# A change to a kernel

A Trainium2 kernel in Tile. Each change is traced through the code before it is run; then its result is given, and at the end why.

## The inputs

From the reference program:

~~~python
D_MODEL = 1024
BATCH = 1
SEQ = 256
DEPTH = 1
GRID_W = 64
CTX_LEN = 256
MIX_WIDTH = D_MODEL
ML_HEADS = 4
ML_WIDTH = MIX_WIDTH // 2
ML_V_DIM = ML_WIDTH // ML_HEADS
ML_QK_DIM = ML_V_DIM // 2
HG_WIDTH = MIX_WIDTH - ML_WIDTH
HG_EXPAND = 128
HG_HEADS = HG_WIDTH // HG_EXPAND
CHUNK = 64
CONV_K = 3
N_EXPERTS = 32
TOP_K = 4
D_EXPERT = D_MODEL
SWIGLU_LIMIT = 7.0
SWIGLU_ALPHA = 1.702
MOE_BLOCK = 256
EPS = 1e-6
IN_SPLITS = (2 * ML_HEADS * ML_QK_DIM, ML_WIDTH, ML_WIDTH, 4 * ML_HEADS, 2 * HG_WIDTH, HG_WIDTH, HG_WIDTH, HG_WIDTH)
IN_WIDTH = sum(IN_SPLITS)
kernel_name = 'hybrid_mlstm_hgrn2_moe_dit'
_drawn_inputs = setup_inputs
def setup_inputs(seed: int = 0) -> dict:
    key = jax.random.key(seed)
    ks = jax.random.split(key, 28)
    nrm = lambda k, shape, scale: jax.random.normal(k, shape, jnp.float32) * scale
    D = D_MODEL
    mlstm_gate_b = jnp.concatenate([
        nrm(ks[9], (DEPTH, 2, ML_HEADS), 0.1),
        jnp.linspace(3.0, 6.0, ML_HEADS) + nrm(ks[10], (DEPTH, 2, ML_HEADS), 0.1)], axis=1)
    return {
        'x': nrm(ks[0], (BATCH, SEQ, D), 1.0),
        'c': nrm(ks[1], (BATCH, D), 1.0),
        'ctx': nrm(ks[2], (BATCH, CTX_LEN, D), 1.0),
        'c_ctx': nrm(ks[3], (D,), 1.0),
        'w_ada': nrm(ks[4], (DEPTH, D, 6 * D), 0.5 * D ** -0.5),
        'b_ada': nrm(ks[5], (DEPTH, 6 * D), 0.02),
        'norm1_g': 1.0 + nrm(ks[6], (DEPTH, D), 0.02),
        'w_in': nrm(ks[7], (DEPTH, D, IN_WIDTH), D ** -0.5),
        'mlstm_conv': nrm(ks[8], (DEPTH, CONV_K, CONV_K, 2 * ML_HEADS * ML_QK_DIM), 1.0 / CONV_K),
        'mlstm_gate_b': mlstm_gate_b,
        'mlstm_norm_g': 1.0 + nrm(ks[11], (DEPTH, ML_WIDTH), 0.02),
        'hgrn_conv': nrm(ks[12], (DEPTH, CONV_K, CONV_K, 2 * HG_WIDTH), 1.0 / CONV_K),
        'hgrn_f_b': 1.0 + nrm(ks[13], (DEPTH, 2, HG_WIDTH), 0.5),
        'hgrn_lb_raw': nrm(ks[14], (DEPTH, HG_WIDTH), 0.5),
        'hgrn_norm_g': 1.0 + nrm(ks[15], (DEPTH, HG_WIDTH), 0.02),
        'w_out': nrm(ks[16], (DEPTH, MIX_WIDTH, D), MIX_WIDTH ** -0.5),
        'norm2_g': 1.0 + nrm(ks[17], (DEPTH, D), 0.02),
        'router_w': nrm(ks[18], (DEPTH, D, N_EXPERTS), D ** -0.5),
        'router_b': nrm(ks[19], (DEPTH, N_EXPERTS), 0.01),
        'w_gu': nrm(ks[20], (DEPTH, N_EXPERTS, D, 2 * D_EXPERT), D ** -0.5),
        'b_gu': nrm(ks[21], (DEPTH, N_EXPERTS, 2 * D_EXPERT), 0.02),
        'w_down': nrm(ks[22], (DEPTH, N_EXPERTS, D_EXPERT, D), D_EXPERT ** -0.5),
        'b_down': nrm(ks[23], (DEPTH, N_EXPERTS, D), 0.02),
        'final_g': 1.0 + nrm(ks[24], (D,), 0.02),
    }
def setup_inputs(seed=0):
    import zlib
    import numpy as np
    out = dict(_drawn_inputs(seed))
    spreads = {}
    factors = {'norm1_g': 5.671,
     'mlstm_norm_g': 200.0,
     'hgrn_f_b': 4.803,
     'hgrn_norm_g': 22.686,
     'router_b': 32.696,
     'b_gu': 64.0,
     'b_down': 200.0,
     'final_g': 22.297,
     'c_ctx': 4.8,
     'mlstm_conv': 2.745,
     'norm2_g': 30.024}
    for name, (base, spread) in spreads.items():
        noise = np.random.default_rng([zlib.crc32(name.encode()), seed]).standard_normal(out[name].shape)
        drawn = base * np.exp(spread * noise) if base else spread * noise
        out[name] = __import__('jax').numpy.asarray(drawn.astype(out[name].dtype))
    for name, factor in factors.items():
        out[name] = (out[name] * factor).astype(out[name].dtype)
    return out
~~~

## The kernel

This version passes the check below. Parts that the changes do not touch are left out, as marked.

~~~python
from contextlib import ExitStack
import numpy as np
import concourse.bass as bass
import concourse.tile as tile
from concourse import mybir
from concourse._compat import with_exitstack
FT = mybir.dt.float32
FR = mybir.dt.float32r
BF = mybir.dt.bfloat16
I32 = mybir.dt.int32
U8 = mybir.dt.uint8
AF = mybir.ActivationFunctionType
OP = mybir.AluOpType
AX = mybir.AxisListType
EPS = 1e-6
D = 1024
T = 256
NE = 32
CAP = 64
@with_exitstack
def tile_hybrid_backbone(
    ctx: ExitStack, tc: tile.TileContext,
# ... lines 23 to 29 stand in the diff
    act = nc.scalar.activation
    dve = nc.vector
    PSUM = bass.MemoryType.PSUM
    def dump(name, ap):
        if dbg is not None and name in dbg:
            nc.gpsimd.dma_start(dbg[name], ap)
    def bcast(src, n):
        return bass.AP(tensor=src.tensor, offset=src.offset, ap=[[0, 128], [1, n]])
    consts = ctx.enter_context(tc.tile_pool(name="consts", bufs=1))
    ring = ctx.enter_context(tc.tile_pool(name="ring", bufs=NR))
    split = ctx.enter_context(tc.tile_pool(name="split", bufs=SP))
    keep = ctx.enter_context(tc.tile_pool(name="keep", bufs=1))
    ident = consts.tile([128, 128], FT)
    jp = consts.tile([128, 128], I32)
    nc.gpsimd.iota(jp, pattern=[[1, 128]], base=0, channel_multiplier=-1)
    dve.tensor_scalar(ident, jp, 0.0, None, op0=OP.is_equal)
    ones = consts.tile([128, 128], FT)
    dve.memset(ones, 1.0)
    one_c = consts.tile([128, 1], FT)
    dve.memset(one_c, 1.0)
    fold2 = consts.tile([128, CAP], FT)
    dve.tensor_add(fold2, ident[:, :CAP], ident[:, CAP:])
    tri = consts.tile([128, 128], FT)
    dve.tensor_scalar(tri, jp, 0.0, None, op0=OP.is_gt)
# ... lines 54 to 56 left out
    sel = keep.tile([128, 2, NE], FT)
    gate = keep.tile([128, 2, NE], FT)
# ... lines 59 to 63 left out
    def evac(o, i):
        evac_i[0] += 1
        if evac_i[0] % 4:
            act(o, i, AF.Copy)
        else:
            dve.tensor_copy(o, i)
    splits = [0, None, 0, PRI]
    def halves(src):
        i = splits[0] % (SP + splits[2])
        splits[0] += 1
        p = split if i < SP else splits[1]
        wh = p.tile([128, 1024], FR, name="wh")
        wl = p.tile([128, 1024], FR, name="wl")
        with tc.high_priority(min(splits[3], tc.cur_priority)):
            act(wh, src, AF.Copy)
            dve.tensor_sub(wl, src, wh.bitcast(FT))
        return wh, wl
    def rsqrt(o, ssq, n, pool):
        v, w, t = [pool.tile(list(o.shape), FT, name=f"rs{i}", bufs=2) for i in range(3)]
        dve.tensor_scalar(v, ssq, 1.0 / n, EPS, op0=OP.mult, op1=OP.add)
        dve.tensor_scalar(t.bitcast(I32), v.bitcast(I32), 1, None, op0=OP.logical_shift_right)
        dve.tensor_scalar(w, v, -0.5, None, op0=OP.mult)
        dve.tensor_scalar(o.bitcast(I32), t.bitcast(I32), -1.0, float(0x5F3759DF), op0=OP.mult, op1=OP.add)
        for _ in range(3):
            if o.shape[-1] == 1 and len(o.shape) == 2:
                dve.scalar_tensor_tensor(t, o, w, o, op0=OP.mult, op1=OP.mult)
# ... lines 90 to 92 left out
            dve.scalar_tensor_tensor(o, t, 1.5, o, op0=OP.add, op1=OP.mult)
    rings = [None, 0]
    loaded = [0]
    def load_rows(w, r0, nr, c0, ncol):
        i = loaded[0] % (NR + rings[1])
        loaded[0] += 1
        t = (ring if i < NR else rings[0]).tile([128, 2048], FT, name="w")
        v = t.rearrange("p (a f) -> p a f", a=nr)
        nc.sync.dma_start(v, w[r0:r0 + 128 * nr, c0:c0 + ncol].rearrange("(a p) f -> p a f", p=128))
        return v
    front = ExitStack()
# ... lines 104 to 110 stand in the diff
    aacc = [fo.tile([128, D], FT, name=f"aacc{i}") for i in range(3)]
    hss = fo.tile([128, 2, 8], FT, name="hss")
    hr = fo.tile([128, 2, 8], FT, name="hr")
# ... lines 114 to 124 stand in the diff
    hl = ph.tile([128, 8, 512], FR, name="hl")
    front_x = ExitStack()
    px = front_x.enter_context(tc.tile_pool(name="px", bufs=1, side="right"))
    stc = fc.tile([16, 128], FT, name="stc")
    nc.scalar.dma_start(stc[0:8], c[0].rearrange("(b p) -> b p", p=128))
    nc.scalar.dma_start(stc[8:16], c_ctx.rearrange("(b p) -> b p", p=128))
    xin = px.tile([128, 4, D], FT, name="xin")
    wa = [load_rows(w_ada[0], 0, 2, 0, D)]
    nc.sync.dma_start(xin[:, 2:4], x[0].rearrange("(a p) d -> p a d", p=128))
    wa.append(load_rows(w_ada[0], 256, 2, 0, D))
# ... lines 135 to 140 left out
    col = {}
    def stage(name, src, j=0):
        nonlocal r
        n = src.shape[0]
        nc.gpsimd.dma_start(st[r:r + n, j, :], src)
        col[name] = r
        r += n
    stage("ba", b_ada[0, 0:2048].rearrange("(b p) -> b p", p=128))
    stage("g1n", norm1_g[0].rearrange("(b p) -> b p", p=128))
    stage("fb", hg_f_b[0].rearrange("a (b p) -> (a b) p", p=128))
    stage("lb", hg_lb[0].rearrange("(b p) -> b p", p=128))
# ... lines 152 to 157 stand in the diff
        nc.gpsimd.dma_start(gb[32 * g:32 * g + 4, :], ml_gate_b[0, g].rearrange("(h o) -> h o", o=1))
    ptr = bank()
    nc.tensor.transpose(ptr[:, 0:16], stc, ident[0:16, 0:16])
    silc = fc.tile([128, 16], FT, name="silc")
    act(silc, ptr[:, 0:16], AF.Sigmoid)
    dve.tensor_mul(silc, silc, ptr[:, 0:16])
    silr = fc.tile([128, 8, 4], FR, name="silr")
    silv = silc.rearrange("p (w k) -> p k w", w=2)
# ... lines 166 to 168 left out
    dve.tensor_add(fold4, ident[0:4, 0:2], ident[0:4, 2:4])
    ss = fc.tile([128, 4], FT, name="ss")
    r1 = fc.tile([128, 4], FT, name="r1")
    hT = px.tile([128, 8, 512], FT, name="hT")
    for g in (1, 0):
        for a in (2 * g, 2 * g + 1):
            act(hT[:, 2 * a:2 * a + 2].rearrange("p k t -> p (k t)"), xin[:, a], AF.Square, accum_out=ss[:, a:a + 1])
        rsqrt(r1[:, 2 * g:2 * g + 2], ss[:, 2 * g:2 * g + 2], D, fc)
# ... lines 177 to 183 stand in the diff
    ptr = bank()
    nc.tensor.transpose(ptr[:, 0:128], st[:, 0, :], ident)
    nc.tensor.transpose(ptr[:, 128:256], st[:, 1, :], ident)
    cols = fc.tile([128, 256], FT, name="cols")
    dve.tensor_copy(cols, ptr[:, :256])
    hc0 = 128 + col["hc"]
    wgh = px.tile([128, 8, 128], FR, name="wgh")
    wgl = px.tile([128, 8, 128], FR, name="wgl")
# ... lines 192 to 198 left out
    pa = [pj.tile([128, 512], FT, name="pj") for _ in range(4)]
    for g in range(2):
        for q in range(4):
            w = wa.pop(0) if wa else load_rows(w_ada[0], 256 * q, 2, g * D, D)
            for i in range(2):
                k = 2 * q + i
                wh, wl = halves(w[:, i])
                for n in range(2):
                    s = slice(n * 512, (n + 1) * 512)
                    mm(pa[2 * g + n][0:4, :], silr[:, k], wh[:, s], start=(k == 0), stop=False)
                    mm(pa[2 * g + n][0:4, :], silr[:, k], wl[:, s], start=False, stop=(k == 7))
    arow = px.tile([4, 2048], FT, name="arow")
    for n in range(4):
        (act(arow[:, n * 512:(n + 1) * 512], pa[n][0:4, :], AF.Copy) if n % 2 else
# ... lines 213 to 225 left out
    def proj_cols(c0, t0s, parts=None):
        ps = [pj.tile([128, 512], FT, name="pj") for _ in t0s]
        w = None if parts else load_rows(w_in[0], 0, 8, c0, 256)
        for i in range(2):
            wh, wl = parts[i] if parts else halves(w[:, 4 * i:4 * i + 4, :].rearrange("p a f -> p (a f)"))
# ... lines 231 to 239 left out
    def proj_tok(c0, tiles):
        ps = [pj.tile([128, 512], FT, name="pj") for _ in range(len(tiles) // 2)]
        w = load_rows(w_in[0], 0, 8, c0, 256)
        for i in range(2):
            wh, wl = halves(w[:, 4 * i:4 * i + 4, :].rearrange("p a f -> p (a f)"))
# ... lines 245 to 254 left out
    def conv_silu(ps, t0, taps, dst=None, scale=1.0):
# ... lines 256 to 259 left out
        pl = pre[:, 256:].rearrange("p (r c) -> p r c", c=64)
        al = ac[:, 256:].rearrange("p (r c) -> p r c", c=64)
        for i in range(3):
            for j in range(3):
# ... lines 264 to 266 left out
                co, ci, m = max(0, 1 - j), max(0, j - 1), 64 - abs(j - 1)
# ... lines 268 to 273 left out
        dst = ac[:, t0:] if dst is None else dst
# ... lines 275 to 277 left out
    for k in range(8):
# ... lines 279 to 282 left out
        last_hl = dve.tensor_sub(hl[:, k], hm, hh[:, k].bitcast(FT))
# ... lines 284 to 286 left out
    lbc = cols[:, col["lb"]:col["lb"] + 4]
    dve.tensor_sub(lbw, lbc, lbc)
    act(lbw, lbw, AF.Exp)
    dve.reciprocal(lb1, lbw)
    dve.tensor_mul(lbw, lbw, lb1)
    dve.tensor_sub(lb0, lbw, lbw)
    dve.tensor_scalar(lb1, lb0, -1.0, 1.0, op0=OP.mult, op1=OP.add)
# ... lines 294 to 303 left out
    for k in range(8):
        mm(pg, wgh[:, k], hh[:, k], start=(k == 0), stop=False)
        mm(pg, wgh[:, k], hl[:, k], start=False, stop=False)
        mm(pg, wgl[:, k], hh[:, k], start=False, stop=(k == 7))
    front_x.close()
    def rev(ap):
        return ap.rearrange("p (a t) -> p a t", a=2)[:, :, ::-1]
    fs = ExitStack()
    cp = fs.enter_context(tc.tile_pool(name="cp", bufs=1, reuse_waits="tile"))
    fw = fs.enter_context(tc.tile_pool(name="fw", bufs=2, reuse_waits="tile"))
    nc.gpsimd.memset(mv[:, :, :, 128:130], 1.0)
# ... lines 315 to 321 stand in the diff
    M_, mT = MM[0:R, 0, 0:256], MM[0:R, 1, 0:256]
    nc.gpsimd.memset(ig, 0.0)
    nc.gpsimd.memset(fg, 0.0)
    act(ig[0:4], pg[0:4], AF.Identity, bias=gb[0:4])
    act(ig[32:36].rearrange("p (a t) -> p a t", a=2), rev(pg[32:36]), AF.Identity, bias=gb[32:36])
    act(fg[0:4], pg[64:68], AF.Identity, bias=gb[64:68])
    act(fg[32:36].rearrange("p (a t) -> p a t", a=2), rev(pg[96:100]), AF.Identity, bias=gb[96:100])
    dump("ig", ig)
    dump("fg", fg)
    act(t0_, fg, AF.Abs)
    act(t0_, t0_, AF.Exp, scale=-1.0)
    act(t0_, t0_, AF.Ln, bias=one_c[:R])
    dve.scalar_tensor_tensor(fg, fg, 0.0, t0_, op0=OP.min, op1=OP.subtract)
# ... lines 335 to 337 left out
    dve.tensor_tensor_scan(F_, blk, fg, 0.0, op0=OP.mult, op1=OP.add)
    dve.tensor_sub(u_, ig, F_)
    umax = fc.tile([R, 4], FT, name="umax")
    dve.tensor_reduce(umax, u_.rearrange("p (b t) -> p b t", b=4), axis=AX.X, op=OP.max)
    gtot = fc.tile([R, 4], FT, name="gtot")
    dve.tensor_copy(gtot, F_[:, 127:512:128])
    mst = fc.tile([R, 4], FT, name="mst")
    dve.memset(mst, 0.0)
    for b in range(3):
        dve.scalar_tensor_tensor(mst[:, b + 1:b + 2], mst[:, b:b + 1], umax[:, b:b + 1], gtot[:, b:b + 1],
                                 op0=OP.max, op1=OP.add)
    for i in range(2):
        s = slice(256 + 128 * i, 384 + 128 * i)
        dve.tensor_tensor_scan(M_[:, 128 * i:128 * (i + 1)], u_[:, s], u_[:, s], mst[:, 2 + i:3 + i],
                               op0=OP.max, op1=OP.max)
    gs = fc.tile([R, 8], FT, name="gs")
# ... lines 354 to 356 left out
    dve.tensor_scalar(gs[:, 3:6], gs[:, 0:3], gtot[:, 2:3], None, op0=OP.add)
# ... lines 358 to 360 left out
    for a, b, sg in ((0, 4, 1), (32, 36, -1)):
        dve.tensor_tensor(BB[a:b, 0:3], u3[a:b, 0:3, ::sg], gs[a:b, 0:3].unsqueeze(2).to_broadcast([4, 3, 128]), op=OP.add)
        dve.tensor_tensor(BB[a:b, 3:7], u3[a:b, 0:4, ::sg], gs[a:b, 3:7].unsqueeze(2).to_broadcast([4, 4, 128]), op=OP.add)
    nc.gpsimd.memset(NM, 0.0)
    dve.tensor_add(mT, M_, F_[:, 256:])
    dve.tensor_scalar(NM[0:4], M_[0:4], -1.0, None, op0=OP.mult)
    dve.tensor_scalar(NM[32:36], M_[32:36, ::-1], -1.0, None, op0=OP.mult)
    dve.tensor_copy(BB[0:4, 7:9].rearrange("p a t -> p (a t)"), mT[0:4])
    dve.tensor_copy(BB[32:36, 7:9].rearrange("p a t -> p (a t)"), mT[32:36, ::-1])
    pbb = bank()
    for i in range(9):
        nc.tensor.transpose(pbb[:, i * R:(i + 1) * R], BB[:, i, :], ident[0:R, 0:R])
    dve.tensor_copy(bcol[:, 0:7], pbb[:, 0:7 * R].rearrange("p (i r) -> p i r", r=R))
# ... lines 374 to 382 stand in the diff
                h = 2 * hp + i
                b = col["fb"] + 4 * d_ + h
# ... lines 385 to 390 stand in the diff
            b = hc0 + 2 * hp + i
            conv_silu(ps[i], 256, lambda t, b=b: cols[:, b + 8 * t:b + 8 * t + 1], hq[:, i])
        ps = proj_cols(2064 + 256 * hp, (0, 0))
# ... lines 394 to 400 stand in the diff
        return fgt, hq, hv
# ... lines 402 to 408 stand in the diff
            act(WW[:, 3 * d_].rearrange("p (h t) -> p h t", h=2), fl[:, d_], AF.Identity, scale=-1.0, bias=one_c)
        dve.tensor_add(K0, WW[:, 0], WW[:, 3])
        for d_ in range(2):
            dve.tensor_mul(WW[:, 2 - d_].rearrange("p (h t) -> p h t", h=2), hq, fl[:, d_])
        dg = bass.AP(tensor=hsT.tensor, offset=hsT[:, 2:3, 0:1, 0:1].offset,
                     ap=[[hsT.ap[0][0], 128], [256, 2], [512 + 128, 2], [1, 128]])
        def four(p):
            return p.rearrange("p (h a t) -> p h a t", h=2, a=2)
        pd = bank()
        for h in range(2):
            for a in range(2):
                mm(pd[:, (2 * h + a) * 128:(2 * h + a + 1) * 128], K0[:, h * 256 + a * 128:h * 256 + (a + 1) * 128],
                   hq[:, h, a * 128:(a + 1) * 128], start=True, stop=True)
        act(dg, four(pd), AF.Copy)
        Tm = fl
        m = 1
# ... lines 425 to 432 stand in the diff
                act(ql.rearrange("p (b i j) -> p b i j", i=2, j=m),
                    bass.AP(tensor=WW.tensor, offset=WW[:, 1:2, 0:1].offset,
                            ap=[[wst, 128], [2 * m, 2 * bi], [512 + m, 2], [1, m]]), AF.Copy)
                pd = bank()
                for h in range(2):
                    for a in range(2):
                        o = h * 256 + a * 128
                        mm(pd[:, (2 * h + a) * 128:(2 * h + a + 1) * 128], kl[:, o:o + 128], ql[:, o:o + 128], start=True, stop=True)
                lm = lmask[:, m.bit_length() - 1]
                for h in range(2):
                    dve.copy_predicated(dg[:, h], lm.unsqueeze(1).to_broadcast([128, 2, 128]), four(pd)[:, h])
            else:
                pd = bank()
                for h in range(2):
                    o = h * 256
                    mm(pd[:, o:o + 128], WW[:, 0, o:o + 128], WW[:, 2, o + 128:o + 256], start=True, stop=True)
                    mm(pd[:, o + 128:o + 256], WW[:, 3, o + 128:o + 256], WW[:, 1, o:o + 128], start=True, stop=True)
                act(hsT[:, 2, :, 128:256], four(pd)[:, :, 0], AF.Copy)
                act(hsT[:, 3, :, 0:128], four(pd)[:, :, 1], AF.Copy)
# ... lines 452 to 455 left out
            def tot(i):
                if m == 1:
                    return Tm[:, :, :, i::2]
                return Tm[:, :, i::2].unsqueeze(3).to_broadcast([128, 2, 2 * bi, m])
# ... lines 460 to 478 left out
        kc = fgt[:, :, :, 0:256]
        sc = cp.tile([128, 2, 258], FT, name="sc")
        for d_ in range(2):
            e0 = 256 if d_ == 0 else 0
            nc.gpsimd.memset(sc[:, :, e0:e0 + 1], 1.0)
            for h in range(2):
                f = kc[:, d_, h]
                if d_ == 0:
                    dve.tensor_tensor_scan(sc[:, h, 255::-1], f[:, ::-1], f[:, ::-1], 1.0, op0=OP.mult, op1=OP.bypass)
                else:
                    dve.tensor_tensor_scan(sc[:, h, 1:257], f, f, 1.0, op0=OP.mult, op1=OP.bypass)
            act(kc[:, d_], kc[:, d_], AF.Identity, scale=-1.0, bias=one_c)
            o = 1 if d_ == 0 else 0
            last = dve.tensor_mul(kc[:, d_], kc[:, d_], sc[:, :, o:o + 256])
        for h in range(2):
            pc = bank()
            for s in range(2):
                for d_ in range(2):
                    mm(pc[:, s * 256:(s + 1) * 256], kc[:, d_, h, s * 128:(s + 1) * 128],
                       WW[:, 2 - d_, h * 256:(h + 1) * 256], start=(d_ == 0), stop=(d_ == 1))
            act(hsT[:, 0:2, h], pc.rearrange("p (s t) -> p s t", s=2), AF.Copy)
        for a in range(2):
            po = bank()
            for h in range(2):
                for kt in range(4):
                    mm(po[:, h * 128:(h + 1) * 128], hsT[:, kt, h, a * 128:(a + 1) * 128],
# ... lines 505 to 521 stand in the diff
            if b % 2 == 0:
                ps = proj_cols(128 * b, (256, 256) if b == 0 else (0, 0))
            taps = lambda t, b=b: cols[:, m0 + 4 * t + b:m0 + 4 * t + b + 1]
            if b < 2:
                conv_silu(ps[b % 2], 256, taps, mq[:, b], scale=64 ** -0.5)
            else:
                conv_silu(ps[b % 2], 0, taps, mk[:, b - 2])
    def mlstm_v():
        for i in range(2):
            ps = proj_tok(512 + 256 * i, (0, 1, 2, 3))
            for j in range(2):
                act(mv[:, 2 * j:2 * j + 2, 2 * i:2 * i + 2, 0:128], ps[j].rearrange("p a (h d) -> p a h d", h=2), AF.Copy)
    def out_gate(c0, f0, silu):
# ... lines 535 to 571 stand in the diff
        for h in hs:
            act(sqj, yy[:, a, (h % 4) * 128:(h % 4 + 1) * 128], AF.Square, accum_out=hss[:, a, h:h + 1])
        rsqrt(hr[:, a, hs[0]:hs[-1] + 1], hss[:, a, hs[0]:hs[-1] + 1], 128, ep)
# ... lines 575 to 646 stand in the diff
    ce = ep.tile([128, 2, NE], FT, name="ce")
# ... lines 648 to 662 stand in the diff
    def finish(a):
        dve.tensor_add(ss[:, a:a + 1], ss[:, a:a + 1], ss[:, 2 + a:3 + a])
        rsqrt(r1[:, a:a + 1], ss[:, a:a + 1], D, ep)
        for n in range(2):
            f = slice(n * 512, (n + 1) * 512)
            dve.scalar_tensor_tensor(h2[:, a, f], x2[:, a, f], r1[:, a:a + 1], sc2[:, f], op0=OP.mult, op1=OP.mult)
            last = dve.tensor_add(h2[:, a, f], h2[:, a, f], sh2[:, f])
        for k in range(0, 8, 4):
            p_ = bank()
            for i in range(4):
                nc.tensor.transpose(p_[:, i * 128:(i + 1) * 128], h2[:, a, (k + i) * 128:(k + i + 1) * 128], ident)
# ... lines 674 to 680 stand in the diff
        dve.tensor_scalar(sel[:, a], lg[:, a], v4, None, op0=OP.is_gt)
        dve.tensor_reduce(cg[:, a:a + 1], sel[:, a], axis=AX.X, op=OP.add)
        dve.tensor_scalar(cg[:, a:a + 1], cg[:, a:a + 1], -1.0, 4.0, op0=OP.mult, op1=OP.add)
        dve.tensor_scalar(eq[:, a], lg[:, a], v4, None, op0=OP.is_equal)
        dve.tensor_tensor_scan(ce[:, a], eq[:, a], eq[:, a], 0.0, op0=OP.add, op1=OP.bypass)
        dve.scalar_tensor_tensor(eq[:, a], ce[:, a], cg[:, a:a + 1], eq[:, a], op0=OP.is_le, op1=OP.mult)
        dve.tensor_add(sel[:, a], sel[:, a], eq[:, a])
        dve.tensor_scalar(nm[:, a:a + 1], top[:, a, 0:1], -1.0, None, op0=OP.mult)
        act(gate[:, a], lg[:, a], AF.Exp, bias=nm[:, a:a + 1])
        dve.scalar_tensor_tensor(gate[:, a], gate[:, a], 1.0, sel[:, a], op0=OP.mult, op1=OP.mult,
                                 accum_out=gsum[:, a:a + 1])
# ... lines 692 to 733 stand in the diff
    g2b = keep2.tile([128, D], FT)
    nc.gpsimd.dma_start(x2, x[0].rearrange("(a p) d -> p a d", p=128))
    ep2 = front.enter_context(tc.tile_pool(name="ep2", bufs=1, reuse_waits="tile"))
    hT2 = ep2.tile([128, 2, 8, 128], FT, name="hT2")
    bgs = ep2.tile([128, 4, 128], FT, name="bgs")
    nc.gpsimd.dma_start(bgs, b_gu[0].rearrange("e (b f) -> (e b) f", f=128).rearrange("(g p) f -> p g f", p=128))
# ... lines 740 to 755 stand in the diff
    p_ = bank()
    mm(p_[:, 0:NE], tri, sel[:, 0], start=True, stop=True)
    mm(p_[:, NE:2 * NE], ones, sel[:, 0], start=True, stop=False)
    mm(p_[:, NE:2 * NE], tri, sel[:, 1], start=False, stop=True)
    mm(p_[:, 2 * NE:3 * NE], ones, sel[:, 0], start=True, stop=False)
    mm(p_[:, 2 * NE:3 * NE], ones, sel[:, 1], start=False, stop=True)
    dve.scalar_tensor_tensor(posm.rearrange("p a e -> p (a e)"), p_[:, 0:2 * NE], 1.0,
                             sel.rearrange("p a e -> p (a e)"), op0=OP.add, op1=OP.mult)
    dve.tensor_scalar(posm, posm, -1.0, None, op0=OP.add)
    mx = ep.tile([1, 1], FT, name="mx")
    dve.tensor_copy(cnt_i[:, 0:NE], p_[0:1, 2 * NE:3 * NE])
    dve.tensor_reduce(mx, p_[0:1, 2 * NE:3 * NE], axis=AX.X, op=OP.max)
    dve.tensor_copy(cnt_i[:, NE:NE + 1], mx)
    p_ = bank()
    for a in range(2):
        nc.tensor.transpose(p_[0:NE, a * 128:(a + 1) * 128], gate[:, a], ident)
    act(gatT, p_[0:NE, 0:T], AF.Copy)
    dump("gate", gate)
    dump("posm", posm)
    row(3, g2b)
    front.close()
    back = ExitStack()
    eb = back.enter_context(tc.tile_pool(name="eb", bufs=2, reuse_waits="tile"))
    e1 = back.enter_context(tc.tile_pool(name="e1", bufs=1, reuse_waits="tile"))
    split2 = back.enter_context(tc.tile_pool(name="split2", bufs=SP2, reuse_waits="tile"))
    pu = back.enter_context(tc.tile_pool(name="pu", bufs=3, reuse_waits="tile", space=PSUM))
    splits[:] = [0, split2, SP2, 0]
    pm = back.enter_context(tc.tile_pool(name="pm", bufs=2, reuse_waits="tile", space=PSUM))
    def ebank():
        return pm.tile([128, 512], FT, name="pm")
    def dispatch(pos_of, gate_of, nj):
# ... lines 787 to 794 left out
        for k in range(0, 8, 4):
# ... lines 796 to 800 left out
            for j in range(nj):
                pv = p_[:, 0:4 * ns].rearrange("p (i j s) -> p i j s", i=4, j=nj)[:, :, j]
# ... lines 803 to 805 left out
        p_ = ebank()
# ... lines 807 to 810 left out
    def unit(native, wsrc, c0, lhs):
        ps = pu.tile([128, 1024], FT, name="pu")
        for q in range(4):
            w = load_rows(wsrc, q * 256, 2, c0, 1024)
            for i in range(2):
                k = 2 * q + i
                if k in native:
                    parts = ((lhs(k).bitcast(FT), w[:, i]),)
                else:
                    wh, wl = halves(w[:, i])
                    parts = ((lhs(k), wh), (lhs(k), wl))
# ... lines 822 to 827 left out
        p_ = ebank()
# ... lines 829 to 835 left out
    def expert(wg_, wd_, lhs, bias, yp, last=()):
# ... lines 837 to 845 left out
        act(sg, gl, AF.Sigmoid, scale=1.702)
# ... lines 847 to 858 left out
        ps = unit(last or nat[2], wd_, 0, lambda k: aT[:, k].rearrange("p q s -> p (q s)"))
# ... lines 860 to 916 left out
    def finale():
        fgt = ring.tile([128, 2048], FT, name="w")
# ... lines 919 to 950 left out
def kernel(x, c, ctx, c_ctx, w_ada, b_ada, norm1_g, w_in, mlstm_conv, mlstm_gate_b, mlstm_norm_g,
# ... lines 952 to 963 left out
    ins = {k: nc.dram_tensor(f"{k}_dram", v.shape, mybir.dt.from_np(v.dtype), kind="ExternalInput").ap()
# ... lines 965 to 971 left out
~~~

## The check

Each version is built for the chip and then run in the instruction-level simulator with its race detector on. The run must end, and the outputs must be finite and agree with the reference within bounds. A version can fail by a data race, a semaphore race, a deadlock, NaN or inf, wrong values, a read of memory that it has not written, or a refusal by the build. The simulator fills memory that was never written with NaN and refuses most reads of bytes that still belong to an earlier tile. Tile gives a tile its slot at its first write; tiles of one tag take their slots in the order in which the code first writes them, while other ready work may be reordered; a deadlock over slots is found when the kernel is built. The race detector takes semaphore waits and drains, with what follows from them, as order. Queue order serves between TensorE's matmuls and transposes, except in the row-tile case below; on another engine it does not order a compute instruction's write after an earlier compute instruction's read, whatever the distance. It also counts as data races, when nothing orders them, two engines on one PSUM bank and 32-partition quadrant, reads included; two matmuls from different row tiles of one tiling mode into one bank and quadrant; and two Pool instructions in which different Q7 cores both read or both write the same 16 partitions, the cores being counted from each operand's start partition. A wait on an engine's compute instruction covers its earlier compute instructions. Most reads of SBUF or PSUM bytes last written under another tensor's name are refused, padding included.

## Change 1, to the kernel above

~~~diff
--- before.py
+++ after.py
@@ -23,7 +23,7 @@
     x, c, cx, c_ctx, w_ada, b_ada, norm1_g, w_in, ml_conv, ml_gate_b, ml_norm_g,
     hg_conv, hg_f_b, hg_lb, hg_norm_g, w_out, norm2_g, router_w, router_b,
     w_gu, b_gu, w_down, b_down, final_g, out,
-    dbg=None, n_experts=NE, NR=5, NR2=6, SP=3, SP2=2, nat=((2, 5), (4,), (4,)), PJ=4, LASTN=(4, 7), NE_=11, PRI=100,
+    dbg=None, n_experts=NE, NR=5, NR2=6, SP=3, SP2=2, nat=((2, 5), (4,), (4,)), PJ=4, LASTN=(4, 7), NE_=6, PRI=100,
 ):
     nc = tc.nc
     mm = nc.tensor.matmul
@@ -104,7 +104,7 @@
     pj = front.enter_context(tc.tile_pool(name="pj", bufs=PJ, space=PSUM))
     ms = front.enter_context(tc.tile_pool(name="ms", bufs=1, space=PSUM))
     def bank(one=False):
-        return ms.tile([128, 512], FT, name="t", bufs=1) if one else ms.tile([128, 512], FT, name="m", bufs=7 - PJ)
+        return ms.tile([128, 512], FT, name="a" if one else "m", bufs=2)
     fc = front.enter_context(tc.tile_pool(name="fc", bufs=1))
     fo = front.enter_context(tc.tile_pool(name="fo", bufs=1))
     yh = fo.tile([128, 2, 512], FT, name="yh")
@@ -114,11 +114,10 @@
     R = 36
     bcol = fo.tile([128, 9, R], FT, name="bcol")
     NM = fo.tile([R, 256], FT, name="NM")
-    right_m = ExitStack()
-    fm = right_m.enter_context(tc.tile_pool(name="fm", bufs=1, side="right"))
-    mq = fm.tile([128, 2, 256], FT, name="mq")
-    mk = fm.tile([128, 2, 512], FT, name="mk")
-    mv = fm.tile([128, 4, 4, 130], FT, name="mv")
+    ym = fo.tile([128, 2, 512], FT, name="ym")
+    mq = fo.tile([128, 2, 256], FT, name="mq")
+    mk = fo.tile([128, 2, 512], FT, name="mk")
+    mv = fo.tile([128, 4, 4, 130], FT, name="mv")
     right = ExitStack()
     ph = right.enter_context(tc.tile_pool(name="ph", bufs=1, side="right"))
     hh = ph.tile([128, 8, 512], FR, name="hh")
@@ -152,6 +151,8 @@
     stage("mc", ml_conv[0].rearrange("i j (b p) -> (i j b) p", p=128))
     r = 0
     stage("hc", hg_conv[0].rearrange("i j (b p) -> (i j b) p", p=128), 1)
+    stage("mg", ml_norm_g[0].rearrange("(b p) -> b p", p=128), 1)
+    stage("hg", hg_norm_g[0].rearrange("(b p) -> b p", p=128), 1)
     gb = fc.tile([128, 1], FT, name="gb")
     nc.gpsimd.memset(gb, 0.0)
     for g in range(4):
@@ -177,7 +178,7 @@
         for a in (2 * g, 2 * g + 1):
             dve.tensor_scalar(xin[:, a], xin[:, a], r1[:, a:a + 1], None, op0=OP.mult)
     for k in range(8):
-        pb = bank()
+        pb = bank(k % 2)
         for a in range(4):
             nc.tensor.transpose(pb[:, a * 128:(a + 1) * 128], xin[:, a, k * 128:(k + 1) * 128], ident)
         (act(hT[:, k, :], pb, AF.Copy) if k % 2 else dve.tensor_copy(hT[:, k, :], pb))
@@ -315,7 +316,7 @@
     big = cp.tile([128, 4, 2, 256], FT, name="hsT").rearrange("p a h t -> p (a h) t")
     WW = cp.tile([128, 4, 512], FT, name="WW")
     ig, fg, t0_, blk = [big[0:R, 2 * i:2 * i + 2].rearrange("p a t -> p (a t)") for i in range(4)]
-    F_ = fw.tile([128, 512], FT, name="kl")[0:R]
+    F_ = fw.tile([128, 512], FT, name="kl", bufs=1)[0:R]
     u_ = WW[0:R, 3]
     BB = WW[0:R, 0:3].rearrange("p a t -> p (a t)")[:, 0:1152].rearrange("p (a t) -> p a t", t=128)
     MM = cp.tile([128, 2, 258], FT, name="sc")
@@ -374,9 +375,9 @@
     act(bcol[:, 7:9], pbb[:, 7 * R:9 * R].rearrange("p (i r) -> p i r", r=R), AF.Exp, scale=-1.0)
     dump("bcol", bcol)
     def hgrn_inputs(hp, parts=None):
-        fgt = cp.tile([128, 2, 2, 512], FT, name="fgt", bufs=2)
-        hq = cp.tile([128, 2, 256], FT, name="hq", bufs=2)
-        hv = cp.tile([128, 4, 256], FT, name="hv", bufs=2)
+        fgt = cp.tile([128, 2, 2, 512], FT, name="fgt")
+        hq = cp.tile([128, 2, 256], FT, name="hq")
+        hv = cp.tile([128, 4, 256], FT, name="hv")
         for d_, c0 in ((0, 2576), (1, 3088)):
             ps = proj_cols(c0 + 256 * hp, (0, 0), None if d_ else parts)
             for i in range(2):
@@ -385,6 +386,7 @@
                 act(fgt[:, d_, i], ps[i], AF.Sigmoid, bias=cols[:, b:b + 1])
                 act(fgt[:, d_, i], fgt[:, d_, i], AF.Identity, scale=lb1[:, h:h + 1], bias=lb0[:, h:h + 1])
         if hp == 0:
+            gemv(2, aacc[0], last_hl)
             gemv(4, aacc[1], last_hl)
         ps = proj_cols(1552 + 256 * hp, (256, 256))
         for i in range(2):
@@ -394,7 +396,7 @@
         for i in range(2):
             b = hc0 + 4 + 2 * hp + i
             vi = conv_silu(ps[i], 0, lambda t, b=b: cols[:, b + 8 * t:b + 8 * t + 1])
-            pv = bank(True)
+            pv = bank()
             for a in range(4):
                 nc.tensor.transpose(pv[:, a * 128:(a + 1) * 128], vi[:, a * 128:(a + 1) * 128], ident)
             act(hv[:, :, i * 128:(i + 1) * 128], pv.rearrange("p (a d) -> p a d", a=4), AF.Copy)
@@ -402,7 +404,7 @@
     def hgrn_scan(hp, fgt, hq, hv):
         hsT = cp.tile([128, 4, 2, 256], FT, name="hsT")
         WW = cp.tile([128, 4, 512], FT, name="WW")
-        K0 = fw.tile([128, 512], FT, name="kl")
+        K0 = fw.tile([128, 512], FT, name="kl", bufs=1)
         wst = WW.ap[0][0]
         fl = fgt[:, :, :, 256:512]
         for d_ in range(2):
@@ -425,8 +427,8 @@
         while m <= 128:
             bi = 128 // m
             if m <= 64:
-                kl = fw.tile([128, 512], FT, name="kl")
-                ql = fw.tile([128, 512], FT, name="ql")
+                kl = fw.tile([128, 512], FT, name="kl", bufs=1)
+                ql = fw.tile([128, 512], FT, name="ql", bufs=1)
                 act(kl.rearrange("p (b i j) -> p b i j", i=2, j=m),
                     bass.AP(tensor=WW.tensor, offset=WW[:, 0:1, 0:1].offset,
                             ap=[[wst, 128], [2 * m, 2 * bi], [1536 + m, 2], [1, m]]), AF.Copy)
@@ -505,17 +507,16 @@
                        hv[:, kt, h * 128:(h + 1) * 128], start=(kt == 0), stop=(kt == 3))
             act(yh[:, a, 256 * hp:256 + 256 * hp], po[:, 0:256], AF.Copy)
         return last
-    def gemv(i, dst, after, parts=1):
-        nc.gpsimd.memset(dst, 0.0)
-        nc.gpsimd.dma_start(dst[0:1, :], b_ada[0:1, i * D:(i + 1) * D])
-        for q in range(4):
+    def gemv(i, dst, after, qs=range(4)):
+        if qs[0] == 0:
+            nc.gpsimd.memset(dst, 0.0)
+            nc.gpsimd.dma_start(dst[0:1, :], b_ada[0:1, i * D:(i + 1) * D])
+        for q in qs:
             w = load_rows(w_ada[0], 256 * q, 2, i * D, D)
             for j in range(2):
                 k = 2 * q + j
-                for f in range(parts):
-                    s = slice(f * D // parts, (f + 1) * D // parts)
-                    with tc.issue_after(after.ins):
-                        dve.scalar_tensor_tensor(dst[:, s], w[:, j, s], silc[:, k:k + 1], dst[:, s], op0=OP.mult, op1=OP.add)
+                with tc.issue_after(after.ins):
+                    dve.scalar_tensor_tensor(dst, w[:, j], silc[:, k:k + 1], dst, op0=OP.mult, op1=OP.add)
     def mlstm_qk():
         m0 = col["mc"]
         for b in range(4):
@@ -535,37 +536,99 @@
         for i in range(2):
             ps = proj_tok(c0 + 256 * i, (2, 3))[0]
             o = og[:, :, f0 + 256 * i:f0 + 256 * i + 256]
-            act(o, ps, AF.Sigmoid)
             if silu:
+                act(o, ps, AF.Sigmoid)
                 dve.tensor_mul(o, o, ps)
-    gemv(2, aacc[0], last_hl)
+            else:
+                act(o, ps, AF.Copy)
     h0 = hgrn_inputs(0, first)
     scan_end = hgrn_scan(0, *h0)
+    mlstm_qk()
+    mlstm_v()
     h1 = hgrn_inputs(1)
     gemv(3, aacc[2], scan_end)
-    mlstm_v()
-    hgrn_scan(1, *h1)
-    mlstm_qk()
+    fp = right.enter_context(tc.tile_pool(name="dp", bufs=1, side="right"))
+    idb = fp.tile([128, 128], BF, name="idb")
+    dve.tensor_copy(idb, ident)
+    mneg = fp.tile([128, 2, 128], BF, name="mneg")
+    for d_, op in ((0, OP.is_lt), (1, OP.is_gt)):
+        nc.gpsimd.tensor_scalar(mneg[:, d_], jp, 0.0, -1e30, op0=op, op1=OP.mult)
+    last_e = [None, None]
+    def mlstm(tau):
+        ts = slice(tau * 128, (tau + 1) * 128)
+        msT = fp.tile([128, 4, 4, 128], FT, name="msT")
+        for a in range(4):
+            p2 = [bank(True), bank(True)]
+            for b in range(2):
+                for i in range(2):
+                    q = slice(64 * i, 64 * i + 64)
+                    mm(p2[i][:, b * 128:(b + 1) * 128], mk[q, b, a * 128:(a + 1) * 128], mq[q, b, ts], start=True, stop=True)
+            for i in range(2):
+                act(msT[:, a, i::2], p2[i][:, 0:256].rearrange("p (b t) -> p b t", b=2), AF.Copy)
+        for d_ in range(2):
+            B = 2 + (tau if d_ == 0 else 1 - tau)
+            keys_ = [((0, 1, 2, 3)[b] if d_ == 0 else (1, 0, 3, 2)[b], b + (3 if B == 3 else 0)) for b in range(B + 1)]
+            for hp in range(2):
+                r0 = 2 * hp + 32 * d_
+                pn = bank(True)
+                for i in range(4):
+                    mm(pn[:, i * 128:(i + 1) * 128], ident[0:R, r0 + i % 2:r0 + i % 2 + 1].to_broadcast([R, 128]), NM[:, ts],
+                       start=(i == 0), stop=(i < 2), skip_group_check=True)
+                mm(pn[:, 256:512].rearrange("p (i t) -> p i t", i=2), idb, mneg[:, d_].unsqueeze(1).to_broadcast([128, 2, 128]),
+                   start=False, stop=True, skip_group_check=True)
+                AT = []
+                for b, (kt, ci) in enumerate(keys_):
+                    E_ = fp.tile([128, 2, 128], FT, name="E_", bufs=NE_)
+                    for i in range(2):
+                        c0 = (2 * (b == B) + i) * 128
+                        last_e[1] = act(E_[:, i], pn[:, c0:c0 + 128], AF.Exp, bias=bcol[:, ci, r0 + i:r0 + i + 1])
+                    dve.tensor_mul(E_, E_, msT[:, kt, 2 * hp:2 * hp + 2])
+                    AT.append(E_)
+                po = bank(True)
+                for i in range(2):
+                    for j, (kt, _) in enumerate(keys_):
+                        mm(po[:, i * 130:(i + 1) * 130], AT[j][:, i], mv[:, kt, 2 * hp + i], start=(j == 0), stop=(j == B))
+                dn = fp.tile([128, 2], FT, name="dn", bufs=2)
+                pov = po[:, 0:260].rearrange("p (i v) -> p i v", v=130)
+                act(dn, pov[:, :, 128], AF.Abs)
+                dve.tensor_max(dn, dn, bcol[:, 7 + tau, r0:r0 + 2])
+                dve.reciprocal(dn, dn)
+                for i in range(2):
+                    o = ym[:, tau, (2 * hp + i) * 128:(2 * hp + i + 1) * 128]
+                    if d_ == 0:
+                        dve.tensor_scalar(o, pov[:, i, 0:128], dn[:, i:i + 1], None, op0=OP.mult)
+                    else:
+                        dve.scalar_tensor_tensor(o, pov[:, i, 0:128], dn[:, i:i + 1], o, op0=OP.mult, op1=OP.add)
+    mlstm(0)
+    mlstm(1)
+    og = mv.rearrange("p a h v -> p (a h v)")[:, 0:2 * D].rearrange("p (a f) -> p a f", a=2)
+    g1b, sc2, sh2 = aacc[0:3]
+    def row(i, dst):
+        for n in range(2):
+            f = slice(n * 512, (n + 1) * 512)
+            p_ = bank(True)
+            mm(p_, ones, aacc[i][:, f], start=True, stop=True)
+            act(dst[:, f], p_, AF.Identity, bias=one_c) if i == 1 else act(dst[:, f], p_, AF.Copy)
+    for i in range(3):
+        row(i, aacc[i])
+    scan_end = hgrn_scan(1, *h1)
     dump("yh", yh)
     dump("mq", mq)
     dump("mk", mk)
     dump("mv", mv)
     fs.close()
     ep = front.enter_context(tc.tile_pool(name="ep", bufs=1, reuse_waits="tile"))
-    ym = ep.tile([128, 2, 512], FT, name="ym")
     aacc.append(ep.tile([128, D], FT, name="aacc3"))
-    ngb = ep.tile([128, D], FT, name="ngb")
-    nc.gpsimd.dma_start(ngb[:, 0:512], bcast(ml_norm_g, 512))
-    nc.gpsimd.dma_start(ngb[:, 512:1024], bcast(hg_norm_g, 512))
-    n2b = ep.tile([128, D], FT, name="n2b")
-    nc.gpsimd.dma_start(n2b, bcast(norm2_g, D))
+    n2b = ring.tile([128, 2048], FT, name="w")[:, 0:D]
+    loaded[0] += 1
+    nc.sync.dma_start(n2b, bcast(norm2_g, D))
+    dve.tensor_mul(sc2, sc2, n2b)
     rw = ep.tile([128, 8, NE], FT, name="rw")
     nc.gpsimd.dma_start(rw, router_w[0].rearrange("(a p) e -> p a e", p=128))
     rb = ep.tile([128, NE], FT, name="rb")
     nc.gpsimd.dma_start(rb, bcast(router_b, NE))
     yTh = ep.tile([128, 4, T], FR, name="yTh")
     yTl = ep.tile([128, 4, T], FR, name="yTl")
-    og = ep.tile([128, 2, D], FT, name="og")
     def normed(a, hs):
         yy = ym if hs[0] == 0 else yh
         sqj = ep.tile([128, 128], FT, name="sqj")
@@ -575,72 +638,6 @@
         for h in hs:
             s = slice((h % 4) * 128, (h % 4 + 1) * 128)
             dve.scalar_tensor_tensor(yy[:, a, s], yy[:, a, s], hr[:, a, h:h + 1], og[:, a, h * 128:(h + 1) * 128], op0=OP.mult, op1=OP.mult)
-    fp = fs.enter_context(tc.tile_pool(name="dp", bufs=1, reuse_waits="tile"))
-    idb = fp.tile([128, 128], BF, name="idb")
-    dve.tensor_copy(idb, ident)
-    mneg = fp.tile([128, 2, 4, 128], BF, name="mneg")
-    for d_, op in ((0, OP.is_lt), (1, OP.is_gt)):
-        for h in range(4):
-            nc.gpsimd.tensor_scalar(mneg[:, d_, h], jp, 0.0, -1e30, op0=op, op1=OP.mult)
-    msT = fp.tile([128, 4, 4, 256], FT, name="msT")
-    for a in range(4):
-        p2 = [bank(), bank()]
-        for b in range(2):
-            for i in range(2):
-                q = slice(64 * i, 64 * i + 64)
-                mm(p2[i][:, b * 256:(b + 1) * 256], mk[q, b, a * 128:(a + 1) * 128], mq[q, b], start=True, stop=True)
-        for i in range(2):
-            evac(msT[:, a, i::2], p2[i].rearrange("p (b t) -> p b t", b=2))
-    mh = ym
-    last_e = [None]
-    def mlstm(tau):
-        for d_ in range(2):
-            B = 2 + (tau if d_ == 0 else 1 - tau)
-            pn = bank()
-            for h in range(4):
-                r_ = 32 * d_ + h
-                mm(pn[:, h * 128:(h + 1) * 128], ident[0:R, r_:r_ + 1].to_broadcast([R, 128]), NM[:, tau * 128:(tau + 1) * 128],
-                   start=(h == 0), stop=False, skip_group_check=True)
-            keys_ = [((0, 1, 2, 3)[b] if d_ == 0 else (1, 0, 3, 2)[b], b + (3 if B == 3 else 0)) for b in range(B + 1)]
-            AT = {}
-            for b, (kt, ci) in enumerate(keys_):
-                if b == B:
-                    mm(pn, idb, mneg[:, d_].rearrange("p h t -> p (h t)"), start=False, stop=True, skip_group_check=True)
-                for hp in range(2):
-                    E_ = fp.tile([128, 2, 128], FT, name="E_", bufs=NE_)
-                    for i in range(2):
-                        rr = 2 * hp + i + 32 * d_
-                        act(E_[:, i], pn[:, (2 * hp + i) * 128:(2 * hp + i + 1) * 128], AF.Exp, bias=bcol[:, ci, rr:rr + 1])
-                    last_e[0] = dve.tensor_mul(E_, E_, msT[:, kt, 2 * hp:2 * hp + 2, tau * 128:(tau + 1) * 128])
-                    AT[hp, b] = E_
-            for hp in range(2):
-                po = bank()
-                for i in range(2):
-                    h = 2 * hp + i
-                    for j, (kt, _) in enumerate(keys_):
-                        mm(po[:, i * 130:(i + 1) * 130], AT[hp, j][:, i], mv[:, kt, h], start=(j == 0), stop=(j == B))
-                dn = fp.tile([128, 2], FT, name="dn", bufs=2)
-                pov = po[:, 0:260].rearrange("p (i v) -> p i v", v=130)
-                act(dn, pov[:, :, 128], AF.Abs)
-                rr = 2 * hp + 32 * d_
-                dve.tensor_max(dn, dn, bcol[:, 7 + tau, rr:rr + 2])
-                dve.reciprocal(dn, dn)
-                for i in range(2):
-                    o = mh[:, tau, (2 * hp + i) * 128:(2 * hp + i + 1) * 128]
-                    if d_ == 0:
-                        dve.tensor_scalar(o, pov[:, i, 0:128], dn[:, i:i + 1], None, op0=OP.mult)
-                    else:
-                        dve.scalar_tensor_tensor(o, pov[:, i, 0:128], dn[:, i:i + 1], o, op0=OP.mult, op1=OP.add)
-    g1b, sc2, sh2 = aacc[0:3]
-    def row(i, dst):
-        for n in range(2):
-            f = slice(n * 512, (n + 1) * 512)
-            p_ = bank(True)
-            mm(p_, ones, aacc[i][:, f], start=True, stop=True)
-            if i == 1:
-                dve.scalar_tensor_tensor(dst[:, f], p_, 1.0, n2b[:, f], op0=OP.add, op1=OP.mult)
-            else:
-                act(dst[:, f], p_, AF.Copy)
     lg = ep.tile([128, 2, NE], FT, name="lg")
     top = ep.tile([128, 2, 8], FT, name="top")
     eq = ep.tile([128, 2, NE], FT, name="eq")
@@ -648,15 +645,32 @@
     cg = ep.tile([128, 2], FT, name="cg")
     nm = ep.tile([128, 2], FT, name="nm")
     gsum = ep.tile([128, 2], FT, name="gsum")
-    def project(a):
+    def turned(a, y, n0, ks):
         p_ = bank(True)
         for k in range(4):
-            nc.tensor.transpose(p_[:, k * 128:(k + 1) * 128], ym[:, a, k * 128:(k + 1) * 128], ident)
-        act(hT2[:, a, 0:4], p_.rearrange("p (k t) -> p k t", k=4), AF.Copy)
+            nc.tensor.transpose(p_[:, k * 128:(k + 1) * 128], y[:, a, k * 128:(k + 1) * 128], ident)
+        s = slice(a * 128, (a + 1) * 128)
+        for k in range(4):
+            g = cols[:, n0 + k:n0 + k + 1]
+            pk = p_[:, k * 128:(k + 1) * 128]
+            if k in ks:
+                act(yTh[:, k, s], pk, AF.Copy, scale=g)
+                dve.scalar_tensor_tensor(yTl[:, k, s], pk, g, yTh[:, k, s].bitcast(FT), op0=OP.mult, op1=OP.subtract)
+            else:
+                act(hT2[:, a, k], pk, AF.Copy, scale=g)
+    def through(a, k, wh, wl, n):
+        s, f = slice(a * 128, (a + 1) * 128), slice(n * 512, (n + 1) * 512)
+        mm(po_[a][n], yTh[:, k, s], wh[:, f], start=False, stop=False)
+        mm(po_[a][n], yTh[:, k, s], wl[:, f], start=False, stop=False)
+        mm(po_[a][n], yTl[:, k, s], wh[:, f], start=False, stop=False)
+    def project(a):
+        normed(a, range(4, 8))
+        turned(a, yh, 128 + col["hg"], range(3))
         for n in range(2):
             f = slice(n * 512, (n + 1) * 512)
-            for k in range(4):
-                mm(po_[a][n], hT2[:, a, k], wo[k // 2][:, k % 2, f], start=False, stop=(k == 3))
+            for k in range(3):
+                through(a, k, *wo[k], n)
+            mm(po_[a][n], hT2[:, a, 3], wo[3][:, f], start=False, stop=True)
             dve.tensor_mul(h2[:, a, f], po_[a][n], g1b[:, f])
             dve.tensor_add(x2[:, a, f], x2[:, a, f], h2[:, a, f])
             act(h2[:, a, f], x2[:, a, f], AF.Square, accum_out=ss[:, 2 * n + a:2 * n + a + 1])
@@ -674,7 +688,7 @@
             act(hT2[:, a, k:k + 4], p_.rearrange("p (i t) -> p i t", i=4), AF.Copy)
         pl = bank()
         for k in range(8):
-            mm(pl[:, 0:NE], hT2[:, a, k], rw[:, k], start=(k == 0), stop=(k == 7))
+            last_e[1] = mm(pl[:, 0:NE], hT2[:, a, k], rw[:, k], start=(k == 0), stop=(k == 7))
         dve.tensor_add(lg[:, a], pl[:, 0:NE], rb)
         v4 = top[:, a, 3:4]
         dve.max(top[:, a], lg[:, a])
@@ -692,42 +706,33 @@
         dve.reciprocal(gsum[:, a:a + 1], gsum[:, a:a + 1])
         dve.tensor_scalar(gate[:, a], gate[:, a], gsum[:, a:a + 1], None, op0=OP.mult)
         return last
-    mlstm(0)
-    mlstm(1)
-    row(0, g1b)
-    row(1, sc2)
-    out_gate(3600, 512, True)
     out_gate(1024, 0, False)
+    gemv(5, aacc[3], scan_end)
+    out_gate(3600, 512, False)
     right.close()
+    with tc.issue_after(last_e[1].ins):
+        act(og[:, :, 0:512], og[:, :, 0:512], AF.Sigmoid)
     for a in range(2):
-        dve.tensor_mul(og[:, a], og[:, a], ngb)
-        normed(a, range(4, 8))
-    for k in range(0, 4, 2):
-        p_ = bank(True)
-        for i in range(2):
-            for a in range(2):
-                nc.tensor.transpose(p_[:, (2 * i + a) * 128:(2 * i + a + 1) * 128],
-                                    yh[:, a, (k + i) * 128:(k + i + 1) * 128], ident)
-        pv = p_.rearrange("p (i t) -> p i t", i=2)
-        act(yTh[:, k:k + 2], pv, AF.Copy)
-        dve.tensor_sub(yTl[:, k:k + 2], pv, yTh[:, k:k + 2].bitcast(FT))
+        normed(a, range(4))
+        turned(a, ym, 128 + col["mg"], range(4))
     po_ = [[pj.tile([128, 512], FT, name="pj") for _ in range(2)] for _ in range(2)]
     for q in range(2):
-        w = load_rows(w_out[0], 512 + q * 256, 2, 0, D)
+        w = load_rows(w_out[0], q * 256, 2, 0, D)
         for i in range(2):
             k = 2 * q + i
             wh, wl = halves(w[:, i])
             for a in range(2):
-                s = slice(a * 128, (a + 1) * 128)
                 for n in range(2):
-                    f = slice(n * 512, (n + 1) * 512)
-                    mm(po_[a][n], yTh[:, k, s], wh[:, f], start=(k == 0), stop=False)
-                    mm(po_[a][n], yTh[:, k, s], wl[:, f], start=False, stop=False)
-                    mm(po_[a][n], yTl[:, k, s], wh[:, f], start=False, stop=False)
-    wo = [load_rows(w_out[0], q * 256, 2, 0, D) for q in range(2)]
-    row(2, sh2)
-    fs.close()
-    right_m.close()
+                    through(a, k, wh, wl, n)
+    wo = [load_rows(w_out[0], 512 + q * 256, 2, 0, D) for q in range(2)]
+    wo = [halves(wo[0][:, 0]), halves(wo[0][:, 1]), halves(wo[1][:, 0]), wo[1][:, 1]]
+    for a in range(2):
+        gp = og[:, a, 512:]
+        t_ = ep.tile([128, 512], FT, name="gp")
+        sg_ = act(t_, gp, AF.Sigmoid)
+        dve.tensor_mul(gp, gp, t_)
+    with tc.issue_after(sg_.ins):
+        act(ss[:, 0:1], one_c, AF.Exp)
     keep2 = ctx.enter_context(tc.tile_pool(name="keep2", bufs=1, side="right", reuse_waits="tile"))
     x2 = keep2.tile([128, 2, D], FT)
     h2 = keep2.tile([128, 2, D], FT)
@@ -740,16 +745,14 @@
     rings[:] = [ctx.enter_context(tc.tile_pool(name="ring2", bufs=NR2, side="right", reuse_waits="tile")), NR2]
     loaded[0] = 0
     for a in range(2):
-        normed(a, range(4))
         project(a)
     finish(0)
     p_ = bank(True)
     for g in range(4):
         nc.tensor.transpose(p_[:, g * 128:(g + 1) * 128], bgs[:, g], ident)
     act(bgT, p_, AF.Copy)
-    gemv(5, aacc[3], last_e[0], 2)
     finish(1)
-    dump("mh", mh)
+    dump("ym", ym)
     dump("x2", x2)
     dump("h2", h2)
     dump("lg", lg)
~~~

### Trace

1. Hunks in order.
- `NE_` goes from 11 to 6.
- `bank` gets PSUM tags "a" and "m", two buffers each.
- `ym`, `mq`, `mk`, `mv` move to `fo`.
- `mg` and `hg` are staged into `st[:, 1]`, and the `hT` banks alternate by `k % 2`.
- `kl`, `ql`, `fgt`, `hq`, `hv` become single-buffered.
- `gemv(2)` moves into `hgrn_inputs`, and `pv` takes tag "m".
- `gemv` takes `qs` and loses `parts`.
- `out_gate` copies without the sigmoid when `silu` is false.
- `mlstm` is rewritten in pool "dp" on the right side, before `hgrn_scan(1)`.
- `og` becomes a view of `mv`, and `n2b` takes a ring slot.
- `turned` and `through` are new. `project` now takes the hgrn half and the trunk takes the mlstm half.
- Late sigmoids, a dummy Exp into `ss`, and a moved `gemv(5)` follow.

2. PSUM banks. `pj` has 4, tag "a" 2 and tag "m" 2, which makes 8. Each `[128, 512]` FT tile is 2 KiB, one bank. That fits the eight banks per partition in the Trainium skill, page "PSUM — Partial Sum Buffer".

3. Row tiles in `mlstm`. `mk[q...]` with q = 0:64 and 64:128 uses two row positions. Do they meet in one bank? i=0 writes `p2[0]` and i=1 writes `p2[1]`, two live tiles of tag "a" in different banks. The next `a` reuses each slot only after its `act` evacuation, a cross-engine dependency that Tile tracks. Closed.

4. Group in `pn`. i=0 has start=True and clears the bank's bits, then columns 0:128 are written. i=1 to 3 find clear bits and overwrite 128:512. The mask matmul adds on 256:512, where the bits are set. Exponents for b<B read columns 0:256 and b==B reads 256:512 through `2 * (b == B) + i`. The unmasked and masked copies are right.

5. `E_` slots. For tau=0, d_=0: B=2, three tiles. For tau=1, d_=0: B=3, four tiles, all live in `AT` until the `po` matmuls. Six slots hold four, and the next `hp` waits on matmuls already issued. No cycle.

6. Single buffers. `hgrn_inputs(1)` writes `fgt`, `hq`, `hv` after the whole of `hgrn_scan(0)` has been written in program order, so the old tiles are releasable. The order `F_`, `K0`, then `kl` per trip is sequential. `F_` is last read at `mT`, before `K0`. `K0` is read by the four diagonal matmuls before the first loop `kl`. Some scan lines are left out. The printed ones close.

7. `og` as a view. `mv` holds 4*4*130 = 2080 columns and `og` takes 2048. The writes come in `out_gate`, after both `mlstm` calls have read `mv`, under the same tensor name. `normed(a, range(4))` reads 0:512 after the Sigmoid, and `normed(a, range(4, 8))` in `project` reads 512: after `gp` is multiplied by its sigmoid. Written before read.

8. Staged gains. Row count on j=1 is 9*8 = 72, then 4 and 4, reaching 80 of 128. `turned` reads `cols` at `128 + col["mg"] + k`, and `cols` is copied from the transposed `st`. The fill of unused rows is left out, but rows 72 to 79 are written by the DMAs.

9. Adaptation rows. `gemv(2)`, `(4)`, `(3)` fill `aacc[0]`, `[1]`, `[2]`. `row(i, aacc[i])` reads half `f` by matmul, then overwrites the same half, a tracked write after read. i=1 adds one, and `sc2` is multiplied by `n2b` later. The old product (1+s)*n is kept. `n2b` takes one ring slot with `loaded[0] += 1`, so the count stays aligned.

10. Split slots. `wo` makes three `halves`, equal to SP=3, and `wo[1][:, 1]` stays in its ring slot. No `halves` call follows before `project` consumes them. `turned(a, yh, ..., range(3))` rewrites `yTh[:, k, s]` after the trunk matmuls on that slice, and rewrites `hT2` only at k=3. `hT2` is created before `project` and unused by `turned(a, ym, ..., range(4))`. No cycle.

11. Trunk accumulation into `po_`. The removed code had `mm(po_[a][n], yTh[:, k, s], wh[:, f], start=(k == 0), stop=False)`. The new `through` has `start=False` on all three matmuls. At q=0, i=0, k=0, a=0, n=0, the first instruction on the fresh `po_[0][0]` is `start=False`. At k=1 and k=3 nothing changes, and in `project` both `through` and the final `mm(..., start=False, stop=True)` also lack it. Does any printed line start or zero the group? After `po_ = [[pj.tile(...)...]]` come `load_rows`, `halves` and `through`. No memset and no start=True stands between.

12. What lies in those banks? `pj` has four slots and `po_` takes all four. Each had been used by `proj_cols`, `proj_tok` and the first ada product. The last users include the `out_gate` tiles, whose `ps` covers a 512-column output. VectorE and ScalarE reads do not clear the bits. The Trainium skill, page "PSUM — Partial Sum Buffer", says a matmul without `first_mm` accumulates where the bit is set, and that only a `first_mm` write clears bits. So k=0 reads and adds the gate projections left by the previous `pj` tile, which is an accumulation onto bytes last written under another tile's name.

13. How it shows. The simulator follows the bits and refuses most reads of bytes that belong to an earlier tile. The accumulate is such a read. Should it not be counted as a read, `po_` becomes projection residue plus the right sum, enters `h2` and `x2`, and the output is finite but wrong. Should the group check for matmuls act, it would also stop here.

14. Remaining places. The Exp into `ss[:, 0:1]` is overwritten by the Square's `accum_out` before `finish` reads it. `gemv(5)` fills `aacc[3]` before `row(3, g2b)`. The left side loses about 14 KiB in `cp` and 4 KiB or more in `fw`, against 18.1 KiB moved into `fo`; "dp" takes roughly 15 KiB on the right. The full total cannot be formed.

15. Weighing. The missing start on `po_` is certain on every schedule, since all four `pj` banks carry set bits. It comes before any later consumer. The forecast is a refused read of another tile's PSUM data at the first trunk matmul, with wrong values as the second possibility.

Verdict before the run: it reads memory that it has not written, or goes out of bounds (chance of passing: 4 in 100).

### Result

The version read memory that it had not written, or went out of bounds.

~~~text
RuntimeError: Attempt to read data for psum tensor pj_2763 (id: 116) accessed memory that's potentially conflicting with
  - pj_2426 (line 242, id: 110)
~~~

## Trying a fix

Trace steps 11 and 12 found it: pj_2763 fits one of the fresh `po_` tiles, and pj_2426, line 242, is a `proj_tok` tile, by the hunk offsets its `ps` line. A repair has to start each group at trunk k = 0 only, because `project` reuses k = 0 through `through` and must keep accumulating.

~~~diff
--- before.py
+++ after.py
@@ -659,7 +659,7 @@
             else:
                 act(hT2[:, a, k], pk, AF.Copy, scale=g)
-    def through(a, k, wh, wl, n):
+    def through(a, k, wh, wl, n, start=False):
         s, f = slice(a * 128, (a + 1) * 128), slice(n * 512, (n + 1) * 512)
-        mm(po_[a][n], yTh[:, k, s], wh[:, f], start=False, stop=False)
+        mm(po_[a][n], yTh[:, k, s], wh[:, f], start=start, stop=False)
         mm(po_[a][n], yTh[:, k, s], wl[:, f], start=False, stop=False)
         mm(po_[a][n], yTl[:, k, s], wh[:, f], start=False, stop=False)
@@ -724,5 +724,5 @@
             for a in range(2):
                 for n in range(2):
-                    through(a, k, wh, wl, n)
+                    through(a, k, wh, wl, n, start=(k == 0))
     wo = [load_rows(w_out[0], 512 + q * 256, 2, 0, D) for q in range(2)]
     wo = [halves(wo[0][:, 0]), halves(wo[0][:, 1]), halves(wo[1][:, 0]), wo[1][:, 1]]
~~~

Each of the four banks in `po_` now opens with one matmul that clears its bits and overwrites its 512 columns; all later ones, those of `project` included, add to it. No tile, slot or byte is added. The remaining risk is a fault that the early stop hid: `project`, the late gates, the dummy Exp, the fourth gemv or the experts. Their printed lines read as sound, so a pass is the likelier outcome. Chance of passing: 85 in 100.

The patched version passed the check.

The pass confirms that a start at trunk k = 0 is enough and that `project` may keep adding to the same groups; the patched version was not run on a chip. The patch cures the fault, adds no order and gives up nothing of the change. Its hunks act together. The forecast's fear of a second, hidden fault did not come true under this check.

## Why change 1 failed

The rule that decides the case is in the Trainium skill, page "PSUM — Partial Sum Buffer": a matmul without `first_mm` accumulates where the bit is set. Before the change, `start=(k == 0)` on the first trunk matmul of each `po_` tile cleared the bank's bits and overwrote. By that page a chip would add the stale projections to the output product with no error (not run).

The trace in hindsight. Step 11 decided it, by setting `start=(k == 0)` against three `start=False` matmuls and finding no other opener. Step 12 then named projection residue in the `pj` slots, which the message bears out. One statement is false: step 12 has the page say that "only a `first_mm` write clears bits", whereas it also says that a PE transpose of 1- or 2-byte elements clears them. No such transpose is printed on `po_`, so the finding stands. Step 13 left open a refused read, wrong values or a group check; the result settles it as the refused read. Step 6 rested partly on left-out scan lines, and step 14's space total was not formed; the patched version's pass supports both.

To carry over. When matmuls of an accumulation group are moved into a shared helper, check that on each fresh PSUM tile a start=True still comes no later than the first matmul that would otherwise accumulate, and that none falls inside a group whose partial sum is still needed. By the same page, zeroing the region from VectorE first, with no start on any matmul, serves on a trn2 chip as well; the simulator's group check for matmuls was not tried on it. Check also who last wrote that slot.
